# A change to a kernel

A Trainium2 kernel in raw Bass. Each change is traced through the code before it is run; then its result is given, and at the end why.

## The inputs

From the reference program:

~~~python
D_MODEL = 1024
BATCH = 1
SEQ = 512
DEPTH = 1
D_MIX = D_MODEL
D_A = D_MIX // 2
D_B = D_MIX - D_A
N_HEADS_A = 8
HEAD_DIM_A = D_A // N_HEADS_A
N_GROUPS_B = 8
GROUP_DIM_B = D_B // N_GROUPS_B
CHUNK = 128
CONV_WIDTH = 31
D_IN = 2 * D_A + 2 * D_B
D_FF = -(-8 * D_MODEL // (3 * 256)) * 256
N_MOD = 6
EPS = 1e-6
DEPTH_2 = 2
HEAD_DIM = 64
FOX_HEADS = 8
NSA_HEADS = 8
NSA_KV_GROUPS = 2
NSA_GROUP_SIZE = NSA_HEADS // NSA_KV_GROUPS
CMP_BLOCK = 32
CMP_STRIDE = 16
SLC_BLOCK = 64
N_SELECT = 16
WINDOW = 512
Q_BLOCK = 128
POOL_WINDOWS = (2, 4, 8, 16)
POOL_GROUP = D_MODEL // len(POOL_WINDOWS)
FFN_HIDDEN = -(-8 * D_MODEL // (3 * 256)) * 256
RMS_EPS = 1e-6
NEG_INF = -1e30
BIG = 1e30
N_EVEN = (DEPTH_2 + 1) // 2
N_ODD = DEPTH_2 // 2
MIX_WIDTH = (FOX_HEADS + NSA_HEADS) * HEAD_DIM
KV_DIM = NSA_KV_GROUPS * HEAD_DIM
IN_COLS = sum(IN_SIZES)
_drawn_inputs = setup_inputs
def setup_inputs(seed=0):
    out = dict(first_inputs(seed))
    for name, value in second_inputs(seed + 1).items():
        if name != "x":
            out[name + "_2"] = value
    return out
def setup_inputs(seed=0):
    import zlib
    import numpy as np
    out = dict(_drawn_inputs(seed))
    spreads = {}
    factors = {'b_in': 4.644, 'a_ln_g': 4.483, 'a_ln_b': 8.0, 'b_conv_b': 4.27, 'b_gn_b': 6.684}
    for name, (base, spread) in spreads.items():
        noise = np.random.default_rng([zlib.crc32(name.encode()), seed]).standard_normal(out[name].shape)
        drawn = base * np.exp(spread * noise) if base else spread * noise
        out[name] = __import__('jax').numpy.asarray(drawn.astype(out[name].dtype))
    for name, factor in factors.items():
        out[name] = (out[name] * factor).astype(out[name].dtype)
    return out
~~~

## The kernel

This version passes the check below. Parts that the changes do not touch are left out, as marked.

~~~python
from contextlib import ExitStack
import numpy as np
import concourse.bass as bass
from concourse import mybir
F32 = mybir.dt.float32
F32R = mybir.dt.float32r
ALU = mybir.AluOpType
ACT = mybir.ActivationFunctionType
P = 128
S = 512
D = 1024
C = D // P
# ... lines 13 to 19 left out
CF = FF // P
KH = CF // 2
# ... lines 22 to 34 left out
COL = {}
_at = 0
for _n, _w in _SIZES:
    COL[_n] = _at
    _at += _w
NVEC = _at
ADA_N = 8
# ... lines 42 to 46 left out
G = {"w_out": 2, "ffi0": 11, "ffo0": 4, "att5": 2, "att6": 4, "att_out": 2, "ffi1": 11, "ffo1": 4,
     "pool": 1, "ffi2": 11, "ffo2": 4}
ROUND, N0, O0 = {}, {}, {}
LAG = 3
_r, _b, _o = R_P1 + 4, 16, 2 + 16
for _n in ("w_out", "ffi0", "ffo0", "att5", "att6", "att_out", "ffi1", "ffo1", "pool", "ffi2", "ffo2"):
    ROUND[_n], N0[_n], O0[_n] = _r, _b, _o
# ... lines 54 to 56 left out
def build_program(nc, xT, vec, ada_w, w_in, w_out, ffi, ffo, ln_rows, ws, bs, att_w, att_out, bf, pe, w1, w2,
                  pool_w, f2i, f2o, outT):
    ctx = ExitStack()
    with ctx:
        def sb(name, shape, dt=F32):
            return ctx.enter_context(nc.sbuf_tensor(name, shape, dt))
        def sem(name):
            return ctx.enter_context(nc.semaphore(name))
        RAW = [sb(f"raw{i}", [P, KH * P]) for i in range(4)]
        WH = [sb(f"w_hi{i}", [P, KH * P], F32R) for i in range(2)]
        WL = [sb(f"w_lo{i}", [P, KH * P], F32R) for i in range(2)]
        X = sb("x_res", [P, C, S])
# ... lines 69 to 71 left out
        HH = sb("h_hi", [P, C, S], F32R)
        with ExitStack() as sub:
            HS = sub.enter_context(nc.sbuf_tensor("h_scratch", [P, C, S], F32))
        HL = sb("h_lo", [P, C, S], F32R)
        TMP = sb("tmp", [P, 2, S])
        TMP2 = sb("tmp2", [P, 2, S])
        IDN = sb("ident", [P, P])
        VEC = sb("vec_sb", [P, NVEC])
        MOD = sb("mod", [P, 64])
        GS = sb("gs", [P, 3, C])
        PG = sb("pool_gs", [P, C])
        CACT = sb("c_act", [P, C])
        ONE = sb("ones", [P, P])
        STAT = sb("stat", [P, 16])
# ... lines 86 to 89 left out
        DG = TMP2[:, 1, :]
        LX, LA, LE = TMP[0:NH, 0, :], TMP[0:NH, 1, :], TMP2[0:NH, 0, :]
        RQ0 = DG
        PS = [ctx.enter_context(nc.psum_tensor(f"bank{i}", [P, S], F32)) for i in range(2)]
# ... lines 94 to 97 left out
        NS, RB, RB2 = PS[6], PS[7], PS[5]
        PAD = sb("pad_to_row", [P, 8])
        with ExitStack() as life:
            def lb(name, shape, dt=F32):
                return life.enter_context(nc.sbuf_tensor(name, shape, dt))
# ... lines 103 to 124 left out
        with ExitStack() as life:
            def lb2(name, shape, dt=F32):
                return life.enter_context(nc.sbuf_tensor(name, shape, dt))
            with ExitStack() as sub:
                W1B = sub.enter_context(nc.sbuf_tensor("w1b", [P, 2, CMPB, DH], F32))
            AH = lb2("ao_hi", [P, C, S], F32R)
            AL = lb2("ao_lo", [P, C, S], F32R)
# ... lines 132 to 150 left out
            MSK = lb2("mask", [P, S])
# ... lines 152 to 161 left out
            ALB = lb2("alibi", [P, 2, S])
# ... lines 163 to 166 left out
        with ExitStack() as life:
            def lb3(name, shape, dt=F32):
                return life.enter_context(nc.sbuf_tensor(name, shape, dt))
            FH = lb3("hid_hi", [P, CF, S], F32R)
            FL = lb3("hid_lo", [P, CF, S], F32R)
            M = lb3("m_out", [P, C, S])
            RQ = M[:, 0, :]
            SXM, SMM = HS[:, 6, :], HS[:, 7, :]
# ... lines 175 to 180 stand in the diff
        ev = [sem(f"bank{i}_evacuated") for i in range(2)]
        raw_used = sem("raw_block_used")
        ld_ada = [sem(f"ada_block_loaded{i}") for i in range(4)]
        ada_used = sem("ada_block_added")
        ld_late = [sem(f"late_ada_loaded{i}") for i in range(2)]
        late_mul, late_used = sem("late_ada_multiplied"), sem("late_ada_added")
        ada_mul = sem("ada_block_multiplied")
        ada_sum = sem("ada_vector_summed")
# ... lines 189 to 191 left out
        const_ready, pool_chain, c_ready, mod_ready = (sem(n) for n in (
# ... lines 193 to 200 left out
        n_rb = sem("norm_broadcast")
# ... lines 202 to 204 left out
        n_t = sem("normed_chunk")
        n_hi = sem("normed_chunk_hi")
        n_lo = sem("normed_chunk_lo")
        n_xm = sem("x_times_m")
        n_xms = sem("x_times_m_summed")
        n_mms = sem("m_squares_summed")
        n_st = sem("next_mean_square_steps")
# ... lines 212 to 217 stand in the diff
                self.sq, self.used, self.acc, self.t, self.hi, self.lo = at
                self.acc_end = at[2] + n_acc_
        kinds = (("n1", C, 1, C - 1, C, C, C), ("nb", CA, 1, CA - 1, CA, CA, CA), ("na", CA, 1, CA - 1, CA, CA, CA),
                 ("n2", C, 1, C, C, C, C), ("nf", C, 1, C, C, 0, 0), ("q0", 0, 1, 0, 0, C, C),
                 ("r1", C, 1, C, C, 0, 0), ("q1", 0, 1, 0, 0, C, C), ("r2", C, 1, C, C, 0, 0),
                 ("q2", 0, 1, 0, 0, 0, 0), ("r3", C, 1, C, C, 0, 0), ("q3", 0, 1, 0, 0, C, C),
                 ("r4", C, 1, C, C, 0, 0))
        nj, at = {}, [0] * 6
# ... lines 226 to 228 left out
        def split_hi(n, par, s, kc, rnd, first=False):
            nc.scalar.wait_ge(ld[s], 16 * (rnd + 1))
            if not first:
                nc.scalar.wait_ge(mm, n - 1)
            nc.scalar.activation(WH[par][:, 0:kc * P], RAW[s][:, 0:kc * P], ACT.Copy).then_inc(whi, 1)
        def split_lo(n, par, s, kc):
# ... lines 235 to 244 stand in the diff
        def follow(name):
            return {"w_out": (C, ROUND["ffi0"]), "ffi0": (KH, ROUND["ffo0"]), "ffo0": (C, ROUND["att5"]),
                    "att5": (C, ROUND["att6"]), "att6": (C, ROUND["att_out"]), "att_out": (C, ROUND["ffi1"]),
                    "ffi1": (KH, ROUND["ffo1"]), "ffo1": None, "ffi2": (KH, ROUND["ffo2"]), "ffo2": None}[name]
        def kc_of(name):
            return KH if name.startswith("ffo") else C
        def is_last(name, g, t):
            return isinstance(g, int) and g == G[name] - 1 and t == 3
# ... lines 253 to 259 stand in the diff
                for t in range(4):
                    n = N0[name] + 4 * g + t
                    if t < 2:
                        step(n + 2, t % 2, t + 2, kc, ROUND[name] + g)
                    elif not last:
                        step(n + 2, t % 2, t - 2, kc, ROUND[name] + g + 1)
# ... lines 266 to 272 stand in the diff
            split_lo(n, par, s, kc)
        def block(n, par, kc, hi, lo, k0, bank, start, stop, ready=None, between=None):
            pe_ = nc.tensor
            pe_.wait_ge(wlo, n + 1)
            for k in range(kc):
                if ready is not None:
                    pe_.wait_ge(n_lo, ready + k + 1)
                w_h, w_l = WH[par][:, k * P:(k + 1) * P], WL[par][:, k * P:(k + 1) * P]
                pe_.matmul(bank[:, :], w_h, hi[:, k0 + k, :], start=start and k == 0, stop=False)
                pe_.matmul(bank[:, :], w_h, lo[:, k0 + k, :], start=False, stop=False)
                last = pe_.matmul(bank[:, :], w_l, hi[:, k0 + k, :], start=False, stop=stop and k == kc - 1)
# ... lines 284 to 297 stand in the diff
        def pe_phase_renewed(name, q):
            pe_, n = nc.tensor, N0[name]
            def part(t, k):
                w_h, w_l = WH[t][:, k * P:(k + 1) * P], WL[t][:, k * P:(k + 1) * P]
                pe_.matmul(PS[t][:, :], w_h, HH[:, k, :], start=k == 0, stop=False)
                pe_.matmul(PS[t][:, :], w_h, HL[:, k, :], start=False, stop=False)
                return pe_.matmul(PS[t][:, :], w_l, HH[:, k, :], start=False, stop=k == C - 1)
            for step in range(C + LAG):
                if step < C:
                    if step == 0:
                        pe_.wait_ge(ev[0], O0[name] // 2)
                        pe_.wait_ge(wlo, n + 1)
                    pe_.wait_ge(n_lo, q.lo + step + 1)
                    m = part(0, step)
                    if step == C - 1:
                        m.then_inc(mm, 1)
                if step >= LAG:
                    if step == LAG:
                        pe_.wait_ge(ev[1], O0[name] // 2)
                        pe_.wait_ge(wlo, n + 2)
# ... lines 318 to 320 left out
            m.then_inc(mm, 1)
            def later(g, t):
                nc.tensor.wait_ge(ev[t % 2], O0[name] // 2 + 2 * g + t // 2)
# ... lines 324 to 329 left out
        def pe_down(name, hid_ready, behind_first=None):
            def down(g, t):
                if t % 2 == 0:
                    nc.tensor.wait_ge(ev[t // 2], O0[name] // 2 + g)
# ... lines 334 to 349 left out
        def pe_sum_last(nj_):
            nc.tensor.wait_ge(n_acc, nj_.acc_end)
            for i in range(TC):
                nc.tensor.matmul(NS[:, i:i + 1], ACC[:, i * P:(i + 1) * P], ONE[:, 0:1], start=i == 0, stop=False,
                                 skip_group_check=True)
            nc.tensor.wait_ge(n_sq, nj_.sq + C)
            for i in range(TC):
                m = nc.tensor.matmul(NS[:, i:i + 1], TMP[:, 1, i * P:(i + 1) * P], ONE[:, 0:1], start=False,
                                     stop=i == TC - 1, skip_group_check=True)
            m.then_inc(n_used, 1)
        def pe_bcast(nj_, bank=None):
            nc.tensor.wait_ge(n_dg, nj_.turn)
            nc.tensor.matmul((RB if bank is None else bank)[:, :], ONE[:, :], DG, start=True, stop=True).then_inc(n_rb, 1)
# ... lines 363 to 373 left out
        def pe_bcast_next(nj_):
            nc.tensor.wait_ge(n_dg, nj_.turn)
# ... lines 376 to 426 left out
        def act_parts(nj_, K, k0=0, shift=None, behind=None):
            for k in range(K):
                nc.scalar.wait_ge(n_t, nj_.t + k + 1)
                if shift is None:
                    nc.scalar.activation(HH[:, k0 + k, :], TMP[:, k % 2, :], ACT.Copy).then_inc(n_hi, 1)
                else:
                    nc.scalar.activation(HH[:, k0 + k, :], TMP[:, k % 2, :], ACT.Identity,
                                         bias=shift(k)).then_inc(n_hi, 1)
                if behind is not None:
                    behind(k)
        def dve_parts(nj_, K, src, gain, k0=0, shift=None, bank=None, between=None, before_low=None):
            nc.vector.wait_ge(n_rb, nj_.turn)
            def low(k):
                nc.vector.wait_ge(n_hi, nj_.hi + k + 1)
                hi = HH[:, k0 + k, :].bitcast(F32)
# ... lines 442 to 462 left out
        def dve_gated(nj_, name, m, b, gate0, last=False, crossed=False):
            cnt = O0[name] // 2
# ... lines 465 to 485 left out
        def act_gated(nj_, name, m, b, half, gain=None):
            nc.scalar.wait_ge(ev[b], O0[name] // 2 + half + 1)
            nc.scalar.activation(TMP[:, b:b + 1, :], X[:, bass.ds(m, 1), :], ACT.Square).then_inc(n_sq, 1)
            if gain is not None:
                nc.scalar.activation(TMM[:, b:b + 1, :], X[:, bass.ds(m, 1), :], ACT.Square,
                                     scale=GS[:, gain, bass.ds(m, 1)]).then_inc(n_sg, 1)
# ... lines 492 to 535 left out
        def dve_renew(r, q, js, xs, gain, use, spread=True, under_power=None, under_broadcast=None):
# ... lines 537 to 569 left out
        ff = [{k: sem(f"ffn{j}_{k}") for k in ("silu", "hid", "hid_hi", "hid_lo")} for j in range(3)]
        xs = [sem(f"x_renewed{j}") for j in range(5)]
        def act_ffi(name, s, g, t):
            j, o = 2 * g + t // 2, O0[name] // 2 + 2 * g + t // 2
            if t % 2 == 0:
                nc.scalar.wait_ge(mm, N0[name] + 4 * g + t + 1)
                nc.scalar.activation(TMP[:, t // 2, :], PS[0][:, :], ACT.Silu).then_inc(ev[0], 1)
            else:
                nc.scalar.wait_ge(ev[1], o + 1)
                nc.scalar.activation(FH[:, bass.ds(j, 1), :], TMP2[:, t // 2:t // 2 + 1, :],
                                     ACT.Copy).then_inc(s["hid_hi"], 1)
# ... lines 581 to 605 left out
        def dve_ffi(name, s, g, t):
            j, o = 2 * g + t // 2, O0[name] // 2 + 2 * g + t // 2
            if t % 2 == 1:
                nc.vector.wait_ge(mm, N0[name] + 4 * g + t + 1)
                nc.vector.wait_ge(ev[0], o + 1)
                nc.vector.wait_ge(wlo, N0[name] + 4 * g + t + 2)
                nc.vector.tensor_tensor(TMP2[:, t // 2, :], TMP[:, t // 2, :], PS[1][:, :],
                                        ALU.mult).then_inc(ev[1], 1)
                nc.vector.wait_ge(s["hid_hi"], j + 1)
                nc.vector.tensor_tensor(FL[:, bass.ds(j, 1), :], TMP2[:, t // 2:t // 2 + 1, :],
                                        FH[:, bass.ds(j, 1), :].bitcast(F32), ALU.subtract).then_inc(s["hid_lo"], 1)
# ... lines 617 to 725 left out
        def _(pool):
            cnt = [0]
# ... lines 728 to 850 left out
        def _(pe_):
# ... lines 852 to 858 left out
            def ada_rows(j, sem_, count):
                pe_.wait_ge(sem_, count)
                acc = AAC[:, j % 2, :] if j < ADA_N - 2 else LACC[:, j - ADA_N + 2, :]
                bank = PS[4] if j == ADA_N - 1 else PS[5]
                for g in range(4):
                    m = pe_.matmul(bank[32 * g:32 * g + 32, P:3 * P].rearrange("p (c m) -> p c m", c=2), ONE[:, 0:32],
                                   acc.rearrange("p (c g m) -> p g c m", c=2, g=4)[:, g], start=True, stop=True)
                m.then_inc(ada_row, 1)
            def ada_turn(j):
                pe_.wait_ge(ada_flat, j - 1)
                for c in range(2):
                    m = pe_.matmul(PS[5][:, C * j + 4 * c:C * j + 4 * c + 4], AE[max(j - 4, 0)][:, c * P:(c + 1) * P],
                                   SEL4[:, :], start=True, stop=True)
                m.then_inc(ada_sum, 1)
# ... lines 873 to 877 left out
            def first_two(n, bank_count, order, ready, at=None):
                def part(t, k, e):
                    w_h, w_l = WH[t][:, k * P:(k + 1) * P], WL[t][:, k * P:(k + 1) * P]
                    pe_.matmul(PS[t][:, :], w_h, HH[:, k, :], start=e == 0, stop=False)
                    pe_.matmul(PS[t][:, :], w_h, HL[:, k, :], start=False, stop=False)
                    return pe_.matmul(PS[t][:, :], w_l, HH[:, k, :], start=False, stop=e == C - 1)
# ... lines 884 to 993 left out
            def other_half(step):
                if step == 3:
                    pe_sum(nj["na"])
                if step == 4:
                    pe_bcast(nj["na"])
            first_two(N0["w_out"], O0["w_out"] // 2, (4, 5, 6, 7, 0, 1, 2, 3), nj["nb"].lo, other_half)
            for n in range(2, C):
                pe_.wait_ge(ev[n % 2], O0["w_out"] // 2 + n // 2)
# ... lines 1002 to 1013 stand in the diff
                ada_turn(6)
                ada_turn(7)
            pe_down("ffo0", ff[0]["hid_lo"], last_turns)
            pe_sum_last(nj["nf"])
            pe_bcast(nj["nf"])
            pe_sum_cross(nj["q0"], 0)
            def lin(name, g, t, ready=None, between=None):
                pe_.wait_ge(ev[t % 2], O0[name] // 2 + 2 * g + t // 2)
# ... lines 1022 to 1032 left out
            def v_turn(dst, bank, wait_for, cnt, done, src):
                pe_.wait_ge(wait_for, cnt)
# ... lines 1035 to 1050 left out
            def lin_step(name, j, k, first=None, last=None):
                t, n = j % 2, N0[name] + j
                hi, lo = (AH, AL) if name == "att_out" else (HH, HL)
                if first is None:
                    first, last = k == 0, k == C - 1
                if first:
                    pe_.wait_ge(ev[t], O0[name] // 2 + j // 2)
                    pe_.wait_ge(wlo, n + 1)
                w_h, w_l = WH[t][:, k * P:(k + 1) * P], WL[t][:, k * P:(k + 1) * P]
# ... lines 1060 to 1062 left out
                if last:
                    m.then_inc(mm, 1)
# ... lines 1065 to 1082 left out
            def fv_turn(it):
                pe_.wait_ge(ev[0], O0["att6"] // 2 + 2 * it + 2)
# ... lines 1085 to 1091 left out
            def qk(it, x):
# ... lines 1093 to 1108 left out
                else:
                    L = (i + 1) * P
# ... lines 1111 to 1120 left out
            def turn(it, x):
# ... lines 1122 to 1218 left out
            def pool_windows(g):
                pe_.wait_ge(p10["window"], g + 1)
                pe_.wait_ge(p10["zt"], TC * (g + 1))
                for mo in range(2):
                    pe_.wait_ge(ev[mo], O0["pool"] // 2 + g)
                    for i in range(TC):
                        n = P + (2 ** (g + 1) - 1 if i < TC - 1 else 0)
                        m = pe_.matmul(PS[mo][:, i * P:i * P + n], ZT[:, i, 256 * g + P * mo:256 * g + P * mo + P],
                                       PA[:, 0 if i == 0 else 1, g, 0:n], start=i == 0, stop=i == TC - 1,
                                       skip_group_check=True)
# ... lines 1229 to 1242 left out
        def _(act):
            act.wait_ge(ld_vec, 16)
            act.activation(CACT[:, :], VEC[:, COL["c"]:COL["c"] + C], ACT.Silu).then_inc(c_ready, 1)
# ... lines 1246 to 1250 left out
            def group_silu(c):
                act.wait_ge(j1["gx"], c + 1)
                act.activation(CV[:, c, :], CV[:, c, :], ACT.Silu, bias=vcol("gn_b", c),
                               scale=vcol("gn_g", c)).then_inc(j1["yb"], 1)
# ... lines 1255 to 1262 left out
            def before_block(n):
                if n in (4, 6, 8):
                    shifted(n // 2 - 1)
                if n in (6, 8, 10):
                    c = (n - 4) // 2
                    act.wait_ge(j1["conv"], c)
                    act.activation(CV[:, c, :], PS[2 + (c - 1) % 2][:, :], ACT.Identity, bias=vcol("conv_b", c)).then_inc(j1["cv"], 1)
# ... lines 1270 to 1274 left out
                if n == 12:
                    act.wait_ge(j1["v32"], 1)
                    act.activation(R32[:, 1, :], R32[:, 0, :], ACT.Sqrt).then_inc(j1["sd"], 1)
                    for i in range(TC):
                        act.wait_ge(j1["vt"], i + 1)
                        act.activation(VT[:, i, :], (PS[2], PS[3], PS[4], PS[7])[i][:, :], ACT.Copy).then_inc(j1["vtc"], 1)
                    act.wait_ge(j1["r8t"], 1)
                    act.activation(R8[:, :], NS[0:GB, :], ACT.Copy).then_inc(j1["r8"], 1)
# ... lines 1283 to 1288 left out
            def ada_flatten(j):
                act.wait_ge(ada_row, j - 1)
                act.activation(AE[max(j - 4, 0)], (PS[4] if j == ADA_N - 1 else PS[5])[:, P:3 * P], ACT.Copy).then_inc(ada_flat, 1)
            for n in range(16):
# ... lines 1293 to 1297 left out
                act.wait_ge(mm, n + 1)
                b, c = n % 2, n // 2
                if n < 8:
                    if n % 2 == 0:
                        act.activation(V[:, c, :], PS[0][:, :], ACT.Identity, bias=vcol("b_in", n)).then_inc(ev[0], 1)
                    else:
                        if c >= 1:
                            act.wait_ge(j1["y"], c)
                        act.activation(SIG[:, :], PS[1][:, :], ACT.Sigmoid, bias=vcol("b_in", n)).then_inc(ev[1], 1)
                elif n < 12:
                    if n == 8:
                        act.wait_ge(j1["y"], CA)
                    act.activation(V[:, n - 8, :], PS[b][:, :], ACT.Gelu, bias=vcol("b_in", n)).then_inc(ev[b], 1)
                else:
                    act.activation(U[:, n - 12, :], PS[b][:, :], ACT.Gelu, bias=vcol("b_in", n)).then_inc(ev[b], 1)
                if n in (8, 14):
                    ada_flatten(2 + n // 14)
            def last_square(k):
                if k == 1:
                    act.wait_ge(j1["ya"], CA)
                    act.activation(sq_p1(3), YA[:, 3, :], ACT.Square).then_inc(n_sq, 1)
# ... lines 1319 to 1330 stand in the diff
                         lambda g, t: act_gated(nj["nf"], "ffo0", 2 * g + t // 2, t // 2, g, 2) if t % 2 else None, hold=True)
            last_split("ffo0", act_step)
            for k in range(C):
                act.wait_ge(n_t, nj["nf"].t + k + 1)
                act.activation(X[:, k, :], TMP[:, k % 2, :], ACT.Identity, bias=MOD[:, 48 + k:49 + k]).then_inc(xs[0], 1)
                act.activation(HH[:, k, :], TMP[:, k % 2, :], ACT.Identity, bias=GS[:, 0, k:k + 1],
                               scale=vcol("norm_g2", k)).then_inc(n_hi, 1)
            act.wait_ge(n_rb, nj["q0"].turn)
            act.activation(RQ0, RB2[:, :], ACT.Copy).then_inc(rq_ready, 1)
            def beside5(g, t):
                if (g, t) == (0, 1):
                    act.wait_ge(ev[1], O0["att5"] // 2 + 1)
                    act.activation(NG, NG, ACT.Sigmoid).then_inc(a5["ng"], 1)
                elif (g, t) == (0, 2):
                    act.wait_ge(a5["abs"], 1)
                    act.activation(LE, LA, ACT.Exp, scale=-1.0).then_inc(a5["ex"], 1)
                    act.wait_ge(a5["ex"], 1)
                    act.activation(LA, LE, ACT.Ln, bias=1.0).then_inc(a5["lnx"], 1)
                elif (g, t) == (1, 2):
                    act.wait_ge(a5["vt"], 1)
                    act.activation(VST[:, :, :], PS[4][:, :].rearrange("p (a b) -> p a b", a=TC), ACT.Copy).then_inc(a5["vtc"], 1)
# ... lines 1352 to 1362 left out
            def cmp_tail(sl):
                if sl == 3:
                    for kv in range(2):
                        act.wait_ge(a5["g1t"], kv + 1)
                        act.activation(G1[:, kv, :], PS[2 + kv][:, 128:128 + NCMP], ACT.Copy).then_inc(a5["g1"], 1)
                elif sl == 6:
                    for kv in range(2):
                        act.wait_ge(a5["kc2"], kv + 1)
                        act.activation(KCF[:, kv, :], PS[2 + kv][:, 256:256 + NCMP], ACT.Copy).then_inc(a5["kcf"], 1)
                elif sl == 9:
                    act.wait_ge(a5["vct"], 1)
                    act.activation(VCT[:, :], PS[2][0:NCMP, 384:384 + P], ACT.Copy).then_inc(a5["vctc"], 1)
                    act.wait_ge(a5["vt"], 2)
                    act.activation(VWT[:, :, :], PS[5][:, :].rearrange("p (a b) -> p a b", a=TC), ACT.Copy).then_inc(a5["vtc"], 1)
# ... lines 1377 to 1379 left out
            def take(it, x):
# ... lines 1381 to 1387 left out
                act.activation(dst[:, :, 0:L], TB[0:rows, :, 0:L], ACT.Copy).then_inc(a6["pt"], 1)
            def exp(it, x):
# ... lines 1390 to 1396 left out
                else:
                    L = (i + 1) * P
# ... lines 1399 to 1405 left out
            def out_hi(it, b):
                act.wait_ge(a6["pv"], NP_ * it + (NP_ if b else FOX_END))
                act.activation(AH[:, it + 4 * b, :], PS[6 + b][:, :], ACT.Copy).then_inc(a6["oh"], 1)
# ... lines 1409 to 1443 left out
            for g in range(4):
                act.wait_ge(ld[g], 16 * (ROUND["pool"] + 1))
                for k in range(2):
                    ins = act.activation(PWG[:, g, 256 * k:256 * k + 256], RAW[g][:, 256 * k:256 * k + 256], ACT.Copy,
                                         scale=vcol("norm_g2", 32 + 2 * g + k))
# ... lines 1449 to 1451 left out
            def pool_scaled(g):
                act.wait_ge(n_rs, nj["q2"].count)
                for i in range(TC):
                    act.wait_ge(p10["z"], 2 * g + i // 2 + 1)
                    act.activation(ZT[:, i, 256 * g:256 * g + 256],
                                   PS[2 + 2 * (g % 2) + i // 2][:, 256 * (i % 2):256 * (i % 2) + 256], ACT.Copy,
                                   scale=STAT[:, 12 + i:13 + i]).then_inc(p10["zt"], 1)
            def pool_squares(o):
# ... lines 1460 to 1465 left out
                act.activation(ACC if o == 0 else TMP[:, b, :], PS[b][:, :], ACT.Square,
                               scale=vcol("pool_s", o)).then_inc(n_sq, 1)
# ... lines 1468 to 1470 left out
                act.activation(SMM if o == 0 else TMM[:, b, :], PS[b][:, :], ACT.Square,
                               scale=PG[:, o:o + 1]).then_inc(ev[b], 1)
# ... lines 1473 to 1482 left out
        def _(dve):
# ... lines 1484 to 1499 left out
            dve.tensor_tensor(MOD[:, 0:16], PS[5][:, 0:16], VEC[:, COL["ada_b"]:COL["ada_b"] + 16], ALU.add).then_inc(mod_ready, 2)
            dve.wait_ge(mod_ready, 2)
            def gain(slot, scale0, norm):
                return dve.scalar_tensor_tensor(GS[:, slot, :], MOD[:, scale0:scale0 + C], 1.0,
                                                VEC[:, COL[norm]:COL[norm] + C], ALU.add, ALU.mult)
            gain(0, 8, "norm1").then_inc(mod_ready, 1)
            dve.wait_ge(mod_ready, 3)
            dve_parts(nj["n1"], C, lambda k: X[:, k, :], lambda k: GS[:, 0, k:k + 1], shift=lambda k: MOD[:, k:k + 1],
                      between=lambda k: split_lo(1, 1, 1, C) if k == 1 else None)
# ... lines 1509 to 1574 left out
            for n in range(16):
                for e in {7: (0,), 9: (1, 2), 11: (3,)}.get(n, ()):
                    c = CHUNKS[e]
                    dve.wait_ge(j1["gm"], e + 1)
                    dve.tensor_tensor(CV[:, c, :], CV[:, c, :], group_bank(c)[:, :], ALU.subtract).then_inc(j1["xc"], 1)
# ... lines 1580 to 1614 left out
                    taps_done[0] += 1
                ada_step(n)
            def beside(k):
                if k == 2:
                    split_lo(17, 1, 1, C)
            dve_parts(nj["nb"], CA, lambda k: CV[:, k, :], lambda k: vcol("on_b", k), k0=CA, bank=PS[4], between=beside,
                      before_low=lambda: gated(3))
# ... lines 1622 to 1652 stand in the diff
            dve.wait_ge(mod_ready, 8)
            gain(2, 56, "normf").then_inc(mod_ready, 1)
            dve.wait_ge(mod_ready, 9)
            b_ = MOD[:, 48:56]
            dve.tensor_tensor(GS[:, 0, :], b_, VEC[:, COL["norm_g2"]:COL["norm_g2"] + C], ALU.mult).then_inc(coef, 1)
            dve.tensor_tensor(GS[:, 1, :], b_, GS[:, 2, :], ALU.mult).then_inc(coef, 1)
            dve.tensor_tensor(STAT[:, 8:16], b_, b_, ALU.mult).then_inc(coef, 1)
            dve.wait_ge(coef, 3)
            dve.tensor_reduce(CACT[:, 0:1], STAT[:, 8:16], mybir.AxisListType.X, ALU.add).then_inc(coef, 1)
# ... lines 1662 to 1671 left out
            dve.wait_ge(n_rb, nj["nf"].turn)
            def shifted_low(k):
                dve.wait_ge(n_hi, nj["q0"].hi + k + 1)
                dve.scalar_tensor_tensor(HL[:, k, :], X[:, k, :], vcol("norm_g2", k), HH[:, k, :].bitcast(F32), ALU.mult,
                                         ALU.subtract).then_inc(n_lo, 1)
# ... lines 1677 to 1686 left out
            def evac5(g, t):
                bank, b = PS[t % 2], t % 2
                dve.wait_ge(mm, N0["att5"] + 4 * g + t + 1)
                if (g, t) == (0, 0):
                    dve.wait_ge(rq_ready, 1)
                    dve.tensor_tensor(LX, bank[0:NH, :], RQ0[0:NH, :], ALU.mult).then_inc(ev[0], 1)
                    dve.wait_ge(ld_small, 16 * 3)
                    dve.wait_ge(ev[0], O0["att5"] // 2 + 1)
                    dve.tensor_scalar(LX, LX, BF[:, 0:1], None, ALU.add).then_inc(a5["xf"], 1)
                elif (g, t) == (0, 1):
                    dve.tensor_tensor(NG, bank[0:3 * NH, :], RQ0[0:3 * NH, :], ALU.mult).then_inc(ev[1], 1)
# ... lines 1698 to 1700 left out
                elif g == 1:
# ... lines 1702 to 1704 left out
                    dve.tensor_tensor(dst[:, :], bank[:, :], RQ0, ALU.mult).then_inc(ev[b], 1)
                else:
                    kv = t - 2
                    held = (KS, KW)[kv]
                    dve.tensor_tensor(held[:, :], bank[:, :], RQ0, ALU.mult).then_inc(ev[b], 1)
                    dve.wait_ge(ev[b], O0["att5"] // 2 + 2)
# ... lines 1711 to 1716 left out
                if (g, t) == (0, 3):
                    dve.wait_ge(a5["lnx"], 1)
                    dve.scalar_tensor_tensor(LE, LX, 0.0, LA, ALU.min, ALU.subtract).then_inc(a5["lf"], 1)
# ... lines 1720 to 1763 left out
            def score(it, x):
# ... lines 1765 to 1783 left out
                else:
                    L = (i + 1) * P
                    for half in range(2):
                        bias = MSK[:, S - L:S] if kind == "fox" else ALB[:, half, S - L:S]
# ... lines 1788 to 1790 left out
            def norm(it, x):
# ... lines 1792 to 1814 left out
                else:
                    L = (i + 1) * P
# ... lines 1817 to 1861 left out
            def last_product(name):
                dve.wait_ge(ev[1], O0[name] // 2 + 4)
# ... lines 1864 to 1872 left out
            dve.wait_ge(ff[1]["hid_lo"], CF)
# ... lines 1874 to 1879 left out
            def pool_sums(o):
                b = o % 2
                if o == 0:
                    dve.wait_ge(ev[b], O0["pool"] // 2 + o // 2 + 1)
                    dve.tensor_tensor(SXM, M[:, 0, :], X[:, 0, :], ALU.mult).then_inc(n_xms, 2)
# ... lines 1885 to 1892 left out
            def pool_product(o, b):
                dve.wait_ge(ev[b], O0["pool"] // 2 + o // 2 + 1)
                dve.tensor_tensor(TXM[:, b, :], M[:, o, :], X[:, o, :], ALU.mult).then_inc(n_xm, 1)
# ... lines 1896 to 1907 left out
            dve.wait_ge(ff[2]["hid_lo"], CF)
            m_phase("ffo2", "r4")
            dve_diag(nj["r4"], D)
            dve.wait_ge(ev[1], O0["ffo2"] // 2 + 4)
            dve_add_normed(nj["r4"], xs[4])
def _blocks(w):
    k, m = w.shape
    return w.reshape(k // P, P, m // P, P).transpose(2, 1, 0, 3).reshape(m // P, P, k)
def _down(w):
# ... lines 1917 to 1922 stand in the diff
    order = [x for c in range(CA) for x in (val[c:c + 1], gate[c:c + 1])] + [v, u]
    b = _cols(a["b_in"][0])
    bu, bv, bval, bgate = (b[:, 4 * i:4 * i + 4] for i in range(4))
    b_cols = [x for c in range(CA) for x in (bval[:, c:c + 1], bgate[:, c:c + 1])] + [bv, bu]
    taps = np.concatenate([a["b_conv_w"][0], np.zeros((4 * QUADS - TAPS, DA), a["b_conv_w"].dtype)])
# ... lines 1928 to 1934 stand in the diff
    f = _blocks(a["w_ffn_in"][0])
    gu = lambda g_, u_: np.stack([g_, u_], axis=1).reshape(2 * CF, P, D)
    t = a["attn_w_in_2"][0]
    fq, fk, fv = (t[:, 512 * i:512 * (i + 1)] for i in range(3))
    ffw, nq, rest, ng = t[:, 1536:1544], t[:, 1544:2056], t[:, 2056:2824], t[:, 2824:2848]
    pad = lambda m: np.concatenate([m, np.zeros((D, P - m.shape[1]), m.dtype)], axis=1)
    pair = lambda m: m.reshape(m.shape[0], 2, 4, DH).transpose(0, 2, 1, 3).reshape(m.shape[0], 512)
    nqb, fqb, fkb, fvb = _blocks(pair(nq)), _blocks(fq), _blocks(fk), _blocks(fv)
    att = np.concatenate([_blocks(pad(ffw)), _blocks(pad(ng)), _blocks(rest)] +
                         [x[c:c + 1] for c in range(4) for x in (fqb, fkb, fvb, nqb)])
    ow = a["attn_w_out_2"][0]
    ow = np.concatenate([ow[:512], ow[512:].reshape(2, 4, DH, D).transpose(1, 0, 2, 3).reshape(512, D)])
# ... lines 1947 to 1953 stand in the diff
        "ws": a["a_spatial_w"][0].transpose(2, 0, 1), "bs": a["a_spatial_b"][0], "att_w": att,
        "att_out": _blocks(ow), "bf": a["fox_b_f_2"][0].reshape(NH, 1), "pe": a["nsa_cmp_pe_2"][0].transpose(2, 0, 1),
        "w1": a["nsa_cmp_w1_2"][0].reshape(2, CMPB, DH, DH).transpose(2, 0, 1, 3),
        "w2": a["nsa_cmp_w2_2"][0].transpose(1, 0, 2), "pool_w": pw,
        "f2i": np.concatenate([gu(_blocks(a["ffn_w_gate_2"][i]), _blocks(a["ffn_w_up_2"][i])) for i in range(2)]),
        "f2o": np.concatenate([_down(a["ffn_w_down_2"][i]) for i in range(2)]),
# ... lines 1960 to 1973 left out
~~~

## The check

Each version is built for the chip and then run in the instruction-level simulator with its race detector on. The run must end, and the outputs must be finite and agree with the reference within bounds. A version can fail by a data race, a semaphore race, a deadlock, NaN or inf, wrong values, a read of memory that it has not written, or a refusal by the build. The simulator fills memory that was never written with NaN and refuses most reads of bytes that still belong to an earlier tile. The race detector takes semaphore waits and drains, with what follows from them, as order. Queue order serves between TensorE's matmuls and transposes, except in the row-tile case below; on another engine it does not order a compute instruction's write after an earlier compute instruction's read, whatever the distance. It also counts as data races, when nothing orders them, two engines on one PSUM bank and 32-partition quadrant, reads included; two matmuls from different row tiles of one tiling mode into one bank and quadrant; and two Pool instructions in which different Q7 cores both read or both write the same 16 partitions, the cores being counted from each operand's start partition. A wait on an engine's compute instruction covers its earlier compute instructions. Most reads of SBUF or PSUM bytes last written under another tensor's name are refused, padding included.

## Change 1, to the kernel above

~~~diff
--- before.py
+++ after.py
@@ -175,6 +175,21 @@
             TXM, TMM = HS[:, 2:4, :], HS[:, 4:6, :]
             LW, LACC = (M[:, 4 * i:4 * i + 4, :].rearrange("p (r a) s -> p r (a s)", r=2) for i in range(2))
         with ExitStack() as life:
+            for name, shape, dt in (("lead_gap0", [P, 14, S], F32), ("lead_hi_t", [P, C, S], F32R),
+                                    ("lead_gap1", [P, 10, S], F32), ("lead_lo_t", [P, C, S], F32R),
+                                    ("lead_tmp", [P, 2, S], F32), ("shift_halves", [P, C, 2], F32R),
+                                    ("lead_bias_t", [P, 2], F32)):
+                t_ = life.enter_context(nc.sbuf_tensor(name, shape, dt))
+                if name == "lead_hi_t":
+                    LH = t_
+                elif name == "lead_lo_t":
+                    LL = t_
+                elif name == "lead_tmp":
+                    LT = t_
+                elif name == "shift_halves":
+                    SHL = t_
+            LBI = t_[:, :]
+        with ExitStack() as life:
             ZT = life.enter_context(nc.sbuf_tensor("pool_z_tok", [P, TC, D], F32))
         ld = [sem(f"raw_loaded{i}") for i in range(4)]
         whi, wlo, mm = sem("w_hi_ready"), sem("w_lo_ready"), sem("block_multiplied")
@@ -212,6 +227,10 @@
         rq_ready = sem("token_scale_in_sbuf")
         n_sg = sem("gained_squares")
         coef = sem("shift_products")
+        lead_hi, lead_lo = sem("ungained_chunk_hi"), sem("ungained_chunk_lo")
+        lead_sh = sem("shift_halves_ready")
+        lead_rb, lead_rq = sem("lead_broadcast"), sem("lead_token_scale")
+        lead_bias, lead_silu, lead_hid = sem("lead_bias_ready"), sem("lead_silu_ready"), sem("lead_hidden_ready")
         class Norm:
             def __init__(self, count, turn, at, n_acc_):
                 self.count, self.turn = count, turn
@@ -235,10 +254,10 @@
             nc.vector.wait_ge(whi, n + 1)
             nc.vector.tensor_tensor(WL[par][:, 0:kc * P], RAW[s][:, 0:kc * P],
                                     WH[par][:, 0:kc * P].bitcast(F32), ALU.subtract).then_inc(wlo, 1)
-        def groups(eng, count, uniform, body):
+        def groups(eng, count, uniform, body, first=0):
             n = count if uniform else count - 1
             if n:
-                with eng.Fori(0, n) as g:
+                with eng.Fori(first, n) as g:
                     body(g, False)
             if not uniform:
                 body(count - 1, True)
@@ -253,7 +272,7 @@
         def last_split(name, step):
             kc, rnd = follow(name)
             step(N0[name] + 4 * G[name] + 1, 1, 1, kc, rnd)
-        def phase_splits(name, eng, step, evac, hold=False):
+        def phase_splits(name, eng, step, evac, hold=False, first=0):
             kc, nxt = kc_of(name), follow(name)
             uniform = nxt is not None and nxt[0] == kc and not hold
             def body(g, last):
@@ -266,7 +285,7 @@
                     elif nxt is not None and not (hold and t == 3):
                         step(n + 2, t % 2, t - 2, nxt[0], nxt[1])
                     evac(g, t)
-            groups(eng, G[name], uniform, body)
+            groups(eng, G[name], uniform, body, first)
         def act_step(n, par, s, kc, rnd):
             split_hi(n, par, s, kc, rnd)
         def dve_step(n, par, s, kc, rnd):
@@ -284,14 +303,53 @@
                 if between is not None and k < kc - 1:
                     between(k)
             last.then_inc(mm, 1)
-        def pe_phase(name, hi, lo, ready, behind_first):
-            def up(g, t, lows=None):
-                nc.tensor.wait_ge(ev[t % 2], O0[name] // 2 + 2 * g + t // 2)
-                block(N0[name] + 4 * g + t, t % 2, C, hi, lo, 0, PS[t % 2], True, True, lows)
-            for t in range(4):
-                up(0, t, ready if t == 0 else None)
+        def pe_phase_led(name, hi, lo, ready, inside_lead, behind_lead, behind_first):
+            pe_, n, cnt = nc.tensor, N0[name], O0[name] // 2
+            def up(g, t):
+                nc.tensor.wait_ge(ev[t % 2], cnt + 2 * g + t // 2)
+                block(n + 4 * g + t, t % 2, C, hi, lo, 0, PS[t % 2], True, True)
+            def part(t, w, h_, l_, k):
+                w_h, w_l = WH[w][:, k * P:(k + 1) * P], WL[w][:, k * P:(k + 1) * P]
+                pe_.matmul(PS[t][:, :], w_h, h_[:, k, :], start=k == 0, stop=False)
+                pe_.matmul(PS[t][:, :], w_h, l_[:, k, :], start=False, stop=False)
+                return pe_.matmul(PS[t][:, :], w_l, h_[:, k, :], start=False, stop=k == C - 1)
+            def shift_sums(t):
                 if t == 0:
-                    behind_first()
+                    pe_.wait_ge(lead_sh, 2)
+                for k in range(C):
+                    for e, w in enumerate((WH[t], WL[t])):
+                        m = pe_.matmul(PS[2][:, 2 * t:2 * t + 2], w[:, k * P:(k + 1) * P], SHL[:, k, :],
+                                       start=t == 0 and k == 0 and e == 0, stop=t == 1 and k == C - 1 and e == 1,
+                                       skip_group_check=True)
+                return m
+            for t in range(2):
+                pe_.wait_ge(ev[t], cnt)
+                pe_.wait_ge(wlo, n + t + 1)
+                for k in range(C):
+                    if t == 0:
+                        pe_.wait_ge(lead_lo, k + 1)
+                    part(t, t, LH, LL, k)
+                    if t == 0 and k == 2:
+                        inside_lead()
+                shift_sums(t).then_inc(mm, 1)
+                if t == 0:
+                    behind_lead()
+            for step in range(C + LAG):
+                if step < C:
+                    if step == 0:
+                        pe_.wait_ge(ev[0], cnt + 1)
+                        pe_.wait_ge(wlo, n + 3)
+                    pe_.wait_ge(n_lo, ready + step + 1)
+                    m = part(0, 0, hi, lo, step)
+                    if step == C - 1:
+                        m.then_inc(mm, 1)
+                if step >= LAG:
+                    if step == LAG:
+                        pe_.wait_ge(ev[1], cnt + 1)
+                        pe_.wait_ge(wlo, n + 4)
+                    m = part(1, 1, hi, lo, step - LAG)
+            m.then_inc(mm, 1)
+            behind_first()
             with nc.tensor.Fori(1, G[name]) as g:
                 for t in range(4):
                     up(g, t)
@@ -1002,12 +1060,16 @@
                 block(N0["w_out"] + n, n % 2, C, HH, HL, 0, PS[n % 2], True, True)
                 if n == 4:
                     ada_rows(4, ada_used, C * 3)
-                if n == C - 1:
+                if n == C - 2:
                     ada_turn(4)
-            pe_sum_last(nj["n2"])
-            pe_bcast(nj["n2"])
-            ada_rows(5, ada_used, C * 4)
-            pe_phase("ffi0", HH, HL, nj["n2"].lo, lambda: ada_turn(5))
+            def behind_lead():
+                pe_bcast(nj["n2"])
+                pe_.matmul(PS[3][:, :], ONE[:, :], DG, start=True, stop=True).then_inc(lead_rb, 1)
+            def behind_leads():
+                ada_rows(5, ada_used, C * 4)
+                ada_turn(5)
+            pe_phase_led("ffi0", HH, HL, nj["n2"].lo, lambda: pe_sum_last(nj["n2"]), behind_lead,
+                         behind_leads)
             ada_rows(6, late_used, C)
             ada_rows(7, late_used, 2 * C)
             def last_turns():
@@ -1319,12 +1381,35 @@
                     split_hi(17, 1, 1, C, ROUND["w_out"])
             act_parts(nj["nb"], CA, k0=CA, behind=last_square)
             act_parts(nj["na"], CA)
-            phase_splits("w_out", act, act_step,
-                         lambda g, t: act_gated(nj["n2"], "w_out", 4 * g + t, t % 2, 2 * g + t // 2), hold=True)
+            for n in range(C):
+                if n < C - 1:
+                    split_hi(N0["w_out"] + n + 2, n % 2, (n + 2) % 4, C, ROUND["w_out"] + (n + 2) // 4)
+                act_gated(nj["n2"], "w_out", n, n % 2, n // 2)
+                if n == 0:
+                    act.wait_ge(mod_ready, 6)
+                act.activation(LH[:, n, :], X[:, n, :], ACT.Copy, scale=GS[:, 1, n:n + 1]).then_inc(lead_hi, 1)
             last_split("w_out", act_step)
-            act_parts(nj["n2"], C, shift=lambda k: MOD[:, 24 + k:25 + k])
+            act.wait_ge(mod_ready, 7)
+            act.activation(SHL[:, :, 0], MOD[:, 32:40], ACT.Copy).then_inc(lead_sh, 1)
+            split_hi(N0["ffi0"] + 2, 0, 2, C, ROUND["ffi0"])
+            def beside_chunk(k):
+                if k == 0:
+                    act.wait_ge(lead_rb, 1)
+                    act.activation(RQ0, PS[3][:, :], ACT.Copy).then_inc(lead_rq, 1)
+                if k == 3:
+                    split_hi(N0["ffi0"] + 3, 1, 3, C, ROUND["ffi0"])
+            act_parts(nj["n2"], C, shift=lambda k: MOD[:, 32 + k:33 + k], behind=beside_chunk)
+            act.wait_ge(ev[0], O0["ffi0"] // 2 + 1)
+            act.wait_ge(lead_bias, 1)
+            act.activation(LT[:, 0, :], LT[:, 0, :], ACT.Silu, bias=LBI[:, 0:1]).then_inc(lead_silu, 1)
+            split_hi(N0["ffi0"] + 4, 0, 0, C, ROUND["ffi0"] + 1)
+            act.wait_ge(lead_hid, 1)
+            act.activation(FH[:, 0, :], TMP2[:, 0, :], ACT.Copy).then_inc(ff[0]["hid_hi"], 1)
+            act_ffi("ffi0", ff[0], 0, 2)
+            split_hi(N0["ffi0"] + 5, 1, 1, C, ROUND["ffi0"] + 1)
+            act_ffi("ffi0", ff[0], 0, 3)
             ada_flatten(5)
-            phase_splits("ffi0", act, act_step, lambda g, t: act_ffi("ffi0", ff[0], g, t))
+            phase_splits("ffi0", act, act_step, lambda g, t: act_ffi("ffi0", ff[0], g, t), first=1)
             ada_flatten(6)
             ada_flatten(7)
             phase_splits("ffo0", act, act_step,
@@ -1622,31 +1707,68 @@
             dve_diag(nj["na"], DA)
             dve_parts(nj["na"], CA, lambda k: YA[:, k, :], lambda k: vcol("on_a", k))
             dve_clear_acc(nj["n2"])
-            dve.wait_ge(ada_sum, 3)
-            dve.tensor_tensor(MOD[:, 16:24], PS[5][:, 16:24], VEC[:, COL["ada_b"] + 16:COL["ada_b"] + 24], ALU.add).then_inc(mod_ready, 1)
+            dve.wait_ge(ada_sum, 4)
+            dve.tensor_tensor(MOD[:, 16:32], PS[5][:, 16:32], VEC[:, COL["ada_b"] + 16:COL["ada_b"] + 32], ALU.add).then_inc(mod_ready, 1)
             dve.tensor_tensor(PG[:, :], VEC[:, COL["pool_s"]:COL["pool_s"] + C],
                               VEC[:, COL["norm_g2"] + 40:COL["norm_g2"] + 48], ALU.mult).then_inc(mod_ready, 1)
             dve.wait_ge(mod_ready, 5)
+            gain(1, 24, "norm2").then_inc(mod_ready, 1)
+            def lead_low(k):
+                dve.wait_ge(lead_hi, k + 1)
+                dve.scalar_tensor_tensor(LL[:, k, :], X[:, k, :], GS[:, 1, k:k + 1], LH[:, k, :].bitcast(F32), ALU.mult,
+                                         ALU.subtract).then_inc(lead_lo, 1)
             for n in range(C):
                 if n < C - 1:
                     split_lo(N0["w_out"] + n + 2, n % 2, (n + 2) % 4, C)
+                for k in {C - 3: (0, 1), C - 2: (2, 3), C - 1: (4, 5, 6)}.get(n, ()):
+                    if k == 0:
+                        dve.wait_ge(mod_ready, 6)
+                    lead_low(k)
+                if n == C - 1:
+                    dve.wait_ge(ada_sum, 5)
+                    dve.tensor_tensor(MOD[:, 32:40], PS[5][:, 32:40], VEC[:, COL["ada_b"] + 32:COL["ada_b"] + 40],
+                                      ALU.add).then_inc(mod_ready, 1)
                 dve_gated(nj["n2"], "w_out", (n, N0["w_out"] + n + 1), n % 2, 16, last=n == C - 1)
                 if n < C - 1:
                     ada_step(16 + n)
                 if n == 5:
                     dve.wait_ge(ada_row, 3)
                     dve.tensor_copy(AE[0], PS[5][:, P:3 * P]).then_inc(ada_flat, 1)
+            lead_low(C - 1)
             dve_mean(nj["n2"], D)
-            dve.wait_ge(ada_sum, 5)
-            dve.tensor_tensor(MOD[:, 24:40], PS[5][:, 24:40], VEC[:, COL["ada_b"] + 24:COL["ada_b"] + 40], ALU.add).then_inc(mod_ready, 1)
-            dve.wait_ge(mod_ready, 6)
-            gain(1, 32, "norm2").then_inc(mod_ready, 1)
+            last_split("w_out", dve_step)
+            dve.wait_ge(lead_sh, 1)
+            dve.tensor_tensor(SHL[:, :, 1], MOD[:, 32:40], SHL[:, :, 0].bitcast(F32), ALU.subtract).then_inc(lead_sh, 1)
             dve_diag(nj["n2"], D, mean=False)
-            last_split("w_out", dve_step)
-            dve.wait_ge(mod_ready, 7)
+            def lead_scaled(t):
+                dve.wait_ge(mm, N0["ffi0"] + t + 1)
+                if t == 0:
+                    dve.wait_ge(lead_rq, 1)
+                dve.tensor_tensor(LT[:, t, :], PS[t][:, :], RQ0, ALU.mult).then_inc(ev[t], 1)
+            def beside_chunk(k):
+                if k == 0:
+                    split_lo(N0["ffi0"] + 2, 0, 2, C)
+                if k == 2:
+                    lead_scaled(0)
+                if k == 4:
+                    lead_scaled(1)
+                    dve.tensor_reduce(LBI, PS[2][:, 0:4].rearrange("p (t e) -> p t e", e=2), mybir.AxisListType.X,
+                                      ALU.add).then_inc(lead_bias, 1)
+                    split_lo(N0["ffi0"] + 3, 1, 3, C)
             dve_parts(nj["n2"], C, lambda k: X[:, k, :], lambda k: GS[:, 1, k:k + 1],
-                      shift=lambda k: MOD[:, 24 + k:25 + k])
-            phase_splits("ffi0", dve, dve_step, lambda g, t: dve_ffi("ffi0", ff[0], g, t))
+                      shift=lambda k: MOD[:, 32 + k:33 + k], between=beside_chunk)
+            split_lo(N0["ffi0"] + 4, 0, 0, C)
+            dve.wait_ge(lead_silu, 1)
+            dve.wait_ge(lead_bias, 1)
+            dve.wait_ge(ev[1], O0["ffi0"] // 2 + 1)
+            dve.scalar_tensor_tensor(TMP2[:, 0, :], LT[:, 1, :], LBI[:, 1:2], LT[:, 0, :], ALU.add,
+                                     ALU.mult).then_inc(lead_hid, 1)
+            split_lo(N0["ffi0"] + 5, 1, 1, C)
+            dve.wait_ge(ff[0]["hid_hi"], 1)
+            dve.tensor_tensor(FL[:, 0, :], TMP2[:, 0, :], FH[:, 0, :].bitcast(F32),
+                              ALU.subtract).then_inc(ff[0]["hid_lo"], 1)
+            dve_ffi("ffi0", ff[0], 0, 3)
+            phase_splits("ffi0", dve, dve_step, lambda g, t: dve_ffi("ffi0", ff[0], g, t), first=1)
             dve.wait_ge(ff[0]["hid_lo"], CF)
             dve.wait_ge(ada_sum, ADA_N)
             dve.tensor_tensor(MOD[:, 40:64], PS[5][:, 40:64], VEC[:, COL["ada_b"] + 40:COL["ada_b"] + 64], ALU.add).then_inc(mod_ready, 1)
@@ -1917,6 +2039,7 @@
     return w.reshape(2, KH, P, C, P).transpose(3, 0, 2, 1, 4).reshape(2 * C, P, KH * P)
 def _cols(v):
     return v.reshape(-1, P).T
+MOD_ORDER = np.concatenate([np.arange(D * v, D * v + D) for v in (0, 1, 2, 4, 3, 5)])
 def _layout(a):
     w = a["w_in"][0]
     u, v, val, gate = (_blocks(w[:, i * DA:(i + 1) * DA]) for i in range(4))
@@ -1928,7 +2051,7 @@
     conv = taps.reshape(QUADS, 4, CA, 4, 32).transpose(1, 4, 2, 3, 0).reshape(P, CA * 4 * QUADS)
     conv = np.concatenate([conv, a["b_conv_w"][0][:, :P].T], axis=1)
     vec = np.concatenate([
-        _cols(a["c"][0]), _cols(a["ada_b"][0]), _cols(a["ada_f_b"]), _cols(a["norm1_g"][0]), _cols(a["norm2_g"][0]),
+        _cols(a["c"][0]), _cols(a["ada_b"][0][MOD_ORDER]), _cols(a["ada_f_b"]), _cols(a["norm1_g"][0]), _cols(a["norm2_g"][0]),
         _cols(a["norm_f_g"]), *b_cols, _cols(a["b_gn_g"][0]), _cols(a["b_gn_b"][0]), _cols(a["b_conv_b"][0]), conv,
         _cols(a["out_norm_a_g"][0]), _cols(a["out_norm_b_g"][0]), _cols(a["norm_g_2"].reshape(-1)),
         _cols(a["pool_scale_2"][0])], axis=1)
@@ -1947,7 +2070,7 @@
     pw = a["pool_w_2"][0].reshape(4, 2, P, 2, P).transpose(0, 2, 1, 3, 4).reshape(4, P, 4 * P)
     out = {
         "xT": a["x"][0].T.reshape(C, P, S).transpose(1, 0, 2), "vec": vec,
-        "ada_w": np.concatenate([a["ada_w"][0], a["ada_f_w"]], axis=1).reshape(C, P, ADA_N, D).transpose(
+        "ada_w": np.concatenate([a["ada_w"][0][:, MOD_ORDER], a["ada_f_w"]], axis=1).reshape(C, P, ADA_N, D).transpose(
             2, 0, 1, 3).reshape(ADA_N * C, P, D),
         "w_in": np.concatenate(order), "w_out": _blocks(a["w_out"][0]), "ffi": gu(f[:CF], f[CF:]),
         "ffo": _down(a["w_ffn_out"][0]), "ln_rows": np.stack([a["a_ln_g"][0], a["a_ln_b"][0]]),
~~~

### Trace

1. Hunks in order.
   - Overlay tensors: `LH`, `LL`, `LT`, `SHL`, `LBI`.
   - Seven new semaphores.
   - `groups` and `phase_splits` take `first`.
   - `pe_phase` becomes `pe_phase_led`, using PS[0..3].
   - PE w_out tail: `ada_turn(4)` at n=6, `ada_rows(5)` later.
   - ACT and DVE: w_out loop rewritten, group 0 of ffi0 written out by hand.
   - Host: `MOD_ORDER` swaps vectors 3 and 4 in `ada_b` and `ada_w`.

2. Layout. A chunk of S fp32 is 2 KiB. The gap is 0–28 KiB, `LH` 28–44, gap 44–64, `LL` 64–80, `LT` 80–84, `SHL` 64 bytes at 84 KiB, `LBI` 8 bytes after it. FH is 22 chunks (0–44), FL 44–88, M 88–104. So `LH` lies on FH 14–21, `LL` on FL 10–17, `LT` on FL 18–19, `SHL` and `LBI` on FL 20. The end stays below M, hence off `LW`/`LACC`, and the peak does not grow. Writes of FH[14] and up come at g=7, behind many `mm` waits. Closed.

3. Host order. `(0, 1, 2, 4, 3, 5)` puts scale at MOD 24:32 and shift at 32:40. The code says `gain(1, 24, "norm2")` and `MOD[:, 32 + k:33 + k]` on both engines. Weight columns and bias permute alike, and slots 40:64 do not move. Values agree.

4. `mod_ready`: 3 before; MOD 16:32 gives 4, PG 5, gain 6, MOD 32:40 at n=7 gives 7. The later `dve.wait_ge(mod_ready, 8)` meets the MOD 40:64 write, as the old total did. ACT waits 6 before `LH` and 7 before `SHL`. DVE waits 6 before the first `lead_low`. Closed.

5. Can the modulation waits hang? DVE waits `ada_sum` 4 before the w_out loop. `ada_turn(3)` does not appear in the printed w_out code, so it stands in the omitted lines before it, ahead of PE blocks that need DVE. `ada_turn(4)` at n=6 waits `ada_flat` 3: two from ACT at n=8 and 14, the third from DVE at n=5 after `ada_rows(4)` at PE n=4. DVE at n=7 waits `ada_sum` 5, issued after block 6. No cycle. Its PS[5] read precedes `dve_gated(7)`, whose `ev[1]` PE must see before lead t=1, and `ada_rows(5)` comes later still. No bank conflict.

6. w_out on ACT. n=0 splits block 2 slot 2 round +0; n=3 splits block 5 slot 1 round +1; n=6 splits block 8 slot 0 round +2, which is ffi0's first round. n=7 splits nothing and `last_split` makes ffi0+1. The order equals the old one. `LH[:, n]` reads X after `act_gated` waited `ev`. `lead_low` at n=5, 6, 7 covers 0–1, 2–3, 4–6; chunk 6 needs `lead_hi` 7, which follows `dve_gated(6)`. Chunk 7 follows the loop. `lead_lo` reaches 8.

7. Lead on PE, with n = ffi0. t=0 waits `wlo` n+1 and `lead_lo` k+1. After k=2 it runs `pe_sum_last`, which DVE's `dve_mean` presumably needs; `lead_low(7)` precedes that call, so nothing loops. `shift_sums(0)` waits `lead_sh` 2: ACT after `mod_ready` 7, then DVE after `last_split`, whose ACT half needs only `mm` n. `mm` becomes n+1 after the shift sums, so `split_hi(n+2)` on WH[0] and `split_lo(n+2)` on WL[0] cannot overwrite live weights. t=1 waits nothing from the normed chunks.

8. PS[2]: the first matmul alone carries `start`, clearing the bank's bits; columns 2:4 begin at t=1 with bits clear and overwrite, as the Trainium skill's PSUM page states for disjoint columns. All 32 products add up to (W_hi+W_lo)(s_hi+s_lo). DVE reduces [P,2,2] to [P,2] after `mm` n+2. A VectorE PSUM read is legal, and the moving operand has two contiguous elements.

9. Is RQ0 a hazard, being DG? `pe_bcast` then the PS[3] matmul read DG; ACT writes RQ0 after `lead_rb`, set by the later matmul, and the TensorE page has matmuls complete in program order. `lead_scaled` waits `lead_rq`. `TMP2[:, 1, :]` is rewritten by `dve_ffi(0, 3)` behind DVE's wait on `ev[1]` cnt+1, which the last RQ0 reader raises. Ordered.

10. Chunk phase. ACT k=0 waits `lead_rb`, k=3 waits `mm` n+2. DVE `lead_scaled(0)` at k=2 raises `ev[0]` to cnt+1, k=4 raises `ev[1]`, then `split_lo(n+3)` finds ACT's k=3 split. PE block n+2 waits `ev[0]` cnt+1 and `wlo` n+3; block n+3 waits `ev[1]` cnt+1 and `wlo` n+4. No ring of waits.

11. Hand-written group 0. ACT: Silu after `ev[0]` and `lead_bias`, split n+4 after `mm` n+3, FH[0] after `lead_hid`, TMP[1] Silu raising `ev[0]` to cnt+2, split n+5 after `mm` n+4. DVE takes them in matching order: `lead_hid` behind `lead_silu`, `lead_bias` and `ev[1]`, FL[0] behind `hid_hi` 1, then `dve_ffi` raises `ev[1]` to cnt+2. `act_ffi(0, 3)` waits exactly that. The product (r·G+b)·silu is the right hidden value. Loops then run g=1..9 plus the tail 10, PE g=1..10.

12. `ada_rows(5)` formerly ran before ffi0; now it reads `AAC[:, 1, :]` after `mm` n+4. FH[0], FH[1], FL[0] and FL[1] may be written before it. Do they cover AAC? Its allocation is in omitted lines. If AAC lay at 0–4 or 44–48 KiB this would be a race; no printed line shows that. `ada_flatten(5)` waits `ada_row` 4, which bounds every later ACT write, and AE was already live beside FH. Likewise, whether `LH`, `LL` or `LT` touch ada buffers live in w_out cannot be read; the gaps look sized around such buffers.

13. Weighing: no printed line gives a deadlock, wrong value or illegal operand. The riskiest new accesses are RQ0 over DG, closed by the `lead_rb` wait, and the delayed AAC read, which stays open only through an unseen address. The forecast is a pass, with a data race as the leading alternative.

Verdict before the run: it passes the check (chance of passing: 66 in 100).

### Result

The version passed the check. It also gave the right result on a Trainium2 chip.

## Why change 1 passed

A near version failed with a data race:

~~~text
PsumBankConflict: PSUM bank conflict (core 0): Activation READ(bank7) and the earlier DVE READ(bank7) both use PSUM bank 7, partitions 0-31, and nothing orders them: the earlier instruction is DVE instruction #220 and engine Activation is only synchronized with DVE instructions through #218.
[cut]
~~~

From that version to this one:

~~~diff
--- before.py
+++ after.py
@@ -229,5 +229,6 @@
         coef = sem("shift_products")
         lead_hi, lead_lo = sem("ungained_chunk_hi"), sem("ungained_chunk_lo")
-        lead_sh, lead_rq = sem("shift_halves_ready"), sem("lead_token_scale")
+        lead_sh = sem("shift_halves_ready")
+        lead_rb, lead_rq = sem("lead_broadcast"), sem("lead_token_scale")
         lead_bias, lead_silu, lead_hid = sem("lead_bias_ready"), sem("lead_silu_ready"), sem("lead_hidden_ready")
         class Norm:
@@ -1062,8 +1063,11 @@
                 if n == C - 2:
                     ada_turn(4)
+            def behind_lead():
+                pe_bcast(nj["n2"])
+                pe_.matmul(PS[3][:, :], ONE[:, :], DG, start=True, stop=True).then_inc(lead_rb, 1)
             def behind_leads():
                 ada_rows(5, ada_used, C * 4)
                 ada_turn(5)
-            pe_phase_led("ffi0", HH, HL, nj["n2"].lo, lambda: pe_sum_last(nj["n2"]), lambda: pe_bcast(nj["n2"]),
+            pe_phase_led("ffi0", HH, HL, nj["n2"].lo, lambda: pe_sum_last(nj["n2"]), behind_lead,
                          behind_leads)
             ada_rows(6, late_used, C)
@@ -1391,6 +1395,6 @@
             def beside_chunk(k):
                 if k == 0:
-                    act.wait_ge(n_rb, nj["n2"].turn)
-                    act.activation(RQ0, RB[:, :], ACT.Copy).then_inc(lead_rq, 1)
+                    act.wait_ge(lead_rb, 1)
+                    act.activation(RQ0, PS[3][:, :], ACT.Copy).then_inc(lead_rq, 1)
                 if k == 3:
                     split_hi(N0["ffi0"] + 3, 1, 3, C, ROUND["ffi0"])
~~~

The change makes the token scale reach SBUF while the normed chunks are still being formed. ACT copies it into `RQ0` at chunk 0, and `dve_parts` starts behind `nc.vector.wait_ge(n_rb, nj_.turn)`, likely reading the broadcast in bank 7 (`RB = PS[7]`) for each chunk.

The near version had ACT read that same bank: `act.wait_ge(n_rb, nj["n2"].turn)` and then `act.activation(RQ0, RB[:, :], ACT.Copy)`. Both engines waited for one matmul, and of the two reads that the message names neither waited for the other. The message names exactly this: an Activation READ and a DVE READ of bank 7, partitions 0-31, with ACT synchronized only through DVE #218 while the other read is #220. The rule comes from the Trainium skill's PSUM page and from the check: two engines on one bank and quadrant collide, reads against reads included.

The version here gives ACT its own copy: `pe_.matmul(PS[3][:, :], ONE[:, :], DG, start=True, stop=True).then_inc(lead_rb, 1)`, read as `PS[3]` behind `act.wait_ge(lead_rb, 1)`. DVE keeps bank 7. Because the second matmul also reads `DG`, and `RQ0 = DG`, the wait on `lead_rb` also keeps ACT's write behind both matmul reads, since matmuls complete in program order.

The trace in hindsight. The forecast was right, but no step names the bank conflict that the separate `PS[3]` broadcast avoids. Step 9 comes nearest: it closes the overwrite of `DG` by `lead_rb`, yet does not ask why ACT does not read `RB`. Step 10 traces the chunk phase and weighs no PSUM bank between ACT and DVE.

False: step 1, "Seven new semaphores". The diff adds eight: `lead_hi`, `lead_lo`, `lead_sh`, `lead_rb`, `lead_rq`, `lead_bias`, `lead_silu` and `lead_hid`. The miscount does not touch the forecast.

Steps 2, 5, 7 and 12 rest on left-out lines (overlay bases, `ada_turn(3)`, `dve_mean`, `AAC`). The pass settles the doubt over `AAC` and the lead buffers for the simulator; the chip run gave a right result.

To carry over. When a second engine is given a PSUM result that another engine is already reading, check that the two reads are ordered or lie in different banks or quadrants; a common wait on the producing matmul does not separate them.
